# A change to a kernel

A Trainium2 kernel in raw Bass. Each change is traced through the code before it is run; then its result is given, and at the end why.

## The inputs

From the reference program:

~~~python
D_MODEL = 1024
BATCH = 1
SEQ = 512
DEPTH = 2
ATTN_HEADS = 8
ATTN_HEAD_DIM = 64
ATTN_WIDTH = ATTN_HEADS * ATTN_HEAD_DIM
IDX_HEADS = 4
IDX_HEAD_DIM = 64
MAX_TOPK = 256
Q_BLOCK = 128
HGRN_HEADS = 4
HGRN_KEY_DIM = 128
HGRN_VAL_DIM = 128
HGRN_F_WIDTH = HGRN_HEADS * HGRN_KEY_DIM
HGRN_WIDTH = HGRN_HEADS * HGRN_VAL_DIM
HGRN_CHUNK = 64
D_FF = -(-8 * D_MODEL // (3 * 256)) * 256
ROPE_THETA = 10000.0
EPS = 1e-6
IN_WIDTHS = (ATTN_WIDTH, ATTN_WIDTH, ATTN_WIDTH,
             IDX_HEADS * IDX_HEAD_DIM, IDX_HEAD_DIM, IDX_HEADS,
             HGRN_F_WIDTH, HGRN_F_WIDTH, HGRN_WIDTH, HGRN_WIDTH,
             D_MODEL, D_MODEL)
D_IN = sum(IN_WIDTHS)
DEPTH_2 = 1
N_META = 16
GRID_W = 64
HEAD_DIM = 64
A_HEADS = 8
A_KV_HEADS = 2
A_GROUP = A_HEADS // A_KV_HEADS
A_WIDTH = A_HEADS * HEAD_DIM
A_KV_WIDTH = A_KV_HEADS * HEAD_DIM
B_HEADS = 4
B_VDIM = 2 * HEAD_DIM
B_WIDTH = B_HEADS * B_VDIM
MIX_WIDTH = A_WIDTH + B_WIDTH
_drawn_inputs = setup_inputs
def setup_inputs(seed=0):
    out = dict(first_inputs(seed))
    for name, value in second_inputs(seed + 1).items():
        if name != "x":
            out[name + "_2"] = value
    return out
def setup_inputs(seed=0):
    import zlib
    import numpy as np
    out = dict(_drawn_inputs(seed))
    spreads = {}
    factors = {'norm_mix': 4.128,
     'norm_ffn': 3.59,
     'q_norm': 8.0,
     'k_norm': 8.0,
     'hgrn_norm': 8.0,
     'hgrn_lower_bound': 4.838,
     'a_q_norm_g_2': 8.0,
     'a_k_norm_g_2': 8.0,
     'b_lambda_q2_2': 21.706,
     'b_lambda_k2_2': 64.0,
     'meta_tokens_2': 3.763,
     'b_q_norm_g_2': 8.0,
     'b_k_norm_g_2': 8.0,
     'b_lambda_q1_2': 5.399,
     'b_lambda_k1_2': 8.0,
     'b_subln_g_2': 8.0,
     'ffn_norm_g_2': 8.0}
    for name, (base, spread) in spreads.items():
        noise = np.random.default_rng([zlib.crc32(name.encode()), seed]).standard_normal(out[name].shape)
        drawn = base * np.exp(spread * noise) if base else spread * noise
        out[name] = __import__('jax').numpy.asarray(drawn.astype(out[name].dtype))
    for name, factor in factors.items():
        out[name] = (out[name] * factor).astype(out[name].dtype)
    return out
~~~

## The kernel

This version passes the check below. Parts that the changes do not touch are left out, as marked.

~~~python
from contextlib import ExitStack
import numpy as np
import concourse.bass as bass
from concourse import mybir
F32 = mybir.dt.float32
F32R = mybir.dt.float32r
I32 = mybir.dt.int32
ACT = mybir.ActivationFunctionType
ALU = mybir.AluOpType
AX = mybir.AxisListType
P = 128
D = 1024
T = 512
KT = D // P
TB = T // P
LAYERS = 2
DFF = 2816
FT = DFF // P
# ... lines 19 to 40 left out
V_W = 79
META = 16
TM = T + META
L2 = LAYERS
GRID = 64
R2_NAMES = ("qa0", "qa1", "qa2", "qa3", "qb0", "qb1", "qb2", "qb3", "ka0", "kb0", "kb1", "kb2", "kb3", "mk")
C2_COSA, C2_SINA, C2_COSB, C2_SINB = (TM * i for i in range(4))
# ... lines 48 to 53 stand in the diff
    def tile(name, bank, chunk_end=True):
        tiles.append((name, bank))
        midway[0] += not chunk_end
        ready[name] = ("w_used", len(chunks)) if chunk_end else ("acc_ready", midway[0])
    def first_mixer(l):
        for i, n in enumerate(("ik", "iq0", "iq1", "q0", "q1", "q2", "q3", "k0", "k1", "k2", "k3")):
# ... lines 60 to 93 left out
    for l in range(LAYERS + 1):
        if l < L2:
            first_mixer(l)
        else:
# ... lines 98 to 104 stand in the diff
            chunks.append((l, f"u{i}"))
            tile((l, f"u{i}"), (2 * i + 1) % 4)
        for i in range(FT):
# ... lines 108 to 114 stand in the diff
        before[n], last[b] = last.get(b), n
        seq[n] = used[b]
        used[b] += not n[1].startswith(OTHERWISE)
    index = {n: i for i, n in enumerate(chunks)}
    return chunks, index, ready, bank, seq, before
# ... lines 120 to 126 left out
    before = {0: (0, 0, 0, 0, 0, 0), TB: (1, 1, 1, 0, 0, 1), 2 * TB: (2, 2, 1, 1, 1, 1)}[n]
# ... lines 128 to 132 left out
def program(nc, wst, xin, pos, cst, vec, cst2, meta, gates, out):
    chunks, index, ready, bankof, seq, before = weight_plan()
    ctx = ExitStack()
    with ctx:
# ... lines 137 to 140 left out
        x_sb = sbt("x_sb", 0, KT, T)
        h_hi = sbt("h_hi", 16, KT, T, dt=F32R)
        h_lo = sbt("h_lo", 32, KT, T, dt=F32R)
# ... lines 144 to 147 left out
        rstd = sbt("rstd", 100, T)
        kc = sbt("kc", 102, C_W)
        vecs = sbt("vecs", 106.28125, V_W)
        small = sbt("small", 106.625, 128)
        WK = 107.25
# ... lines 153 to 179 left out
        m_hi = sbt("m_hi", WK, KT, T, dt=F32R)
        m_lo = sbt("m_lo", WK + 16, KT, T, dt=F32R)
# ... lines 182 to 184 left out
        a_hi = sbt("a_hi", WK, FT, T, dt=F32R)
        a_lo = sbt("a_lo", WK + 44, FT, T, dt=F32R)
        ft = [sbt(f"ft{i}", WK + 88 + 2 * i, T) for i in range(2)]
        fs = [sbt(f"fs{i}", WK + 92 + 2 * i, T) for i in range(2)]
        sqb = [sbt(f"sqb{i}", WK + 88 + 2 * i, T) for i in range(2)]
        htb = [sbt(f"htb{i}", WK + 92 + 2 * i, T) for i in range(2)]
        ssum = sbt("ssum", WK + 96, T)
# ... lines 192 to 211 left out
        def bank(b, lo=0, n=512):
            return ps[:, 512 * b + lo:512 * b + lo + n]
        ones, ident, block, causal = (kc[:, P * i:P * i + P] for i in range(4))
        inv = kc[:, C_INV:C_INV + 1]
        eps = small[:, 127:128]
        def sem(name):
            return ctx.enter_context(nc.semaphore(name))
# ... lines 219 to 222 left out
        w_used = sem("w_used")
        acc_ready = sem("acc_ready")
        acc_free = [sem(f"acc_free{i}") for i in range(NB)]
        in_dma = sem("in_dma")
        pos_dma = sem("pos_dma")
# ... lines 228 to 233 stand in the diff
        rstd_ready = sem("rstd_ready")
        ht_ready = sem("ht_ready")
        hi_ready = sem("hi_ready")
        h_ready = sem("h_ready")
# ... lines 238 to 270 left out
        ors_ready = sem("ors_ready")
# ... lines 272 to 286 left out
        m_split = sem("m_split")
# ... lines 288 to 293 left out
        in2_dma = sem("in2_dma")
# ... lines 295 to 300 left out
        lam_exp = sem("lam_exp")
# ... lines 302 to 314 left out
        def complete(name):
            kind, value = ready[name]
            return (w_used if kind == "w_used" else acc_ready), value
# ... lines 318 to 324 stand in the diff
                eng.wait_ge(act_ready, FT * l + int(n[1:]) + 1)
            else:
# ... lines 327 to 329 left out
            def step(ins):
                n[0] += 1
                ins.then_inc(s, 1)
                return n[0]
            def after(k):
                eng.wait_ge(s, k)
            return step, after
        @blk.sync
        def _(eng):
            xt = xin.rearrange("(k p) t -> p k t", p=P)
            for i in range(4):
                eng.dma_start(x_sb[:, 2 * i:2 * i + 2, :], xt[:, 2 * i:2 * i + 2, :]).then_inc(x_dma[i], 16)
# ... lines 342 to 346 left out
            with eng.Fori(1, rounds) as r:
                for s in range(WSLOTS):
                    eng.wait_ge(w_used, r * WSLOTS + (s + 1 - WSLOTS))
                    load(r * WSLOTS + s, s)
            for c in range(rounds * WSLOTS, len(chunks)):
                eng.wait_ge(w_used, c - WSLOTS + 1)
                load(c, c % WSLOTS)
            eng.wait_ge(x_new, 16 * (LAYERS + 1))
            eng.dma_start(out.rearrange("(k p) t -> p k t", p=P), x_sb[:, :, :]).then_inc(out_dma, 16)
            eng.wait_ge(out_dma, 16)
        @blk.gpsimd
        def _(eng):
            rounds = len(chunks) // WSLOTS
            def split(c, s, landed):
# ... lines 361 to 372 left out
        def _(eng):
            step, after = chain(eng, astep)
            eng.dma_start(kc[:, :], cst).then_inc(in_dma, 16)
            eng.dma_start(vecs[:, :], vec).then_inc(in_dma, 16)
            eng.dma_start(posi[:, :], pos.to_broadcast([P, T])).then_inc(pos_dma, 16)
            lbv = [small[:, 64 + 4 * i:68 + 4 * i] for i in range(8)]
            def tables():
                eng.wait_ge(tab_done, 1)
                eng.activation(lbv[1], lbv[1], ACT.Exp).then_inc(tab_done, 1)
                eng.activation(lbv[2], lbv[2], ACT.Exp).then_inc(tab_done, 1)
                eng.wait_ge(tab_done, 4)
                eng.activation(lbv[6], lbv[6], ACT.Ln).then_inc(tab_done, 1)
# ... lines 385 to 388 left out
            def acc(name):
                eng.wait_ge(*complete(name))
# ... lines 391 to 417 stand in the diff
                    eng.dma_start(dst[odd::2, 0:w], src[1 - odd::2, 0:w]).then_inc(rot_dma[g % TURNS], 16)
            def ffn(l):
                chunk0 = index[(l, "g0")]
                def tile(r, s, first):
                    eng.wait_ge(w_used, r * 4 + (chunk0 + 2 * s + 1))
                    if not first:
                        eng.wait_ge(act_ready, r * 2 + (FT * l + s - 1))
                    b = bankof[(l, f"g{s}")]
                    eng.activation(fs[s][:, :], bank(b), ACT.Silu).then_inc(acc_free[b], 1)
                    eng.wait_ge(act_ready, r * 2 + (FT * l + s + 1))
                    eng.activation(a_hi[:, bass.ds(r * 2 + s, 1), :].rearrange("p o t -> p (o t)"), ft[s][:, :], ACT.Copy)\
                       .then_inc(act_top, 1)
# ... lines 430 to 434 left out
            def head_norm_2(r):
# ... lines 436 to 440 left out
                eng.activation(rrs2[r % 2][:, 0:w], rrs2[r % 2][:, 0:w], ACT.Exp, scale=-0.5).then_inc(rrs_ready, 1)
            for l in range(LAYERS):
# ... lines 443 to 445 left out
                for r, n in enumerate(("ik", "iq0", "iq1")):
                    a = acc((l, n))
                    if r == 0:
                        iw_rows = slice(AD, AD + IH)
                        eng.activation(iwt[iw_rows, :], a[iw_rows, :], ACT.Copy, scale=1.0 / 16).then_inc(iw_ready, 1)
# ... lines 451 to 464 left out
                def qk_square(i):
# ... lines 466 to 469 left out
                    eng.activation(rsq[i % 2][:, :], raw[r % TURNS][:, :], ACT.Square).then_inc(rsq_ready, 1)
                def qk_norm(i):
                    eng.wait_ge(rms_ready, 8 * l + i + 1)
                    dst = q_sb[:, i, :] if i < 4 else k_sb[:, i - 4, :]
                    after(step(eng.activation(dst, bank(6 + i % 2), ACT.Ln, scale=1.0 / AD, bias=eps)))
                    eng.activation(dst, dst, ACT.Exp, scale=-0.5).then_inc(rrs_ready, 1)
# ... lines 476 to 496 left out
                for h in range(AH):
                    eng.wait_ge(negm_ready, 8 * l + h + 1)
                    for b in range(TB):
                        nk = NKEYS[b]
                        eng.activation(p_sb[:, b, 0:nk], p_sb[:, b, 0:nk], ACT.Exp, scale=AD ** -0.5,
                                       bias=small[:, 4 + b:5 + b], accum_out=small[:, 8 + b:9 + b])\
                           .then_inc(p_exp, 1)
                    n = (l, f"hq{h}" if h < 4 else f"hg{h - 4}")
                    dst = hq_sb[:, h, :] if h < 4 else hg_sb[:, h - 4, :]
# ... lines 506 to 525 left out
                if l:
                    for h in range(HH):
                        k = step(eng.activation(b_sb[:, h, :], xl[0][:, h, :], ACT.Ln,
                                                scale=lbv[3][:, h:h + 1], bias=small[:, 126:127]))
# ... lines 530 to 560 left out
                eng.activation(small[:, 96:112], small_b, ACT.Exp).then_inc(et_ready, 1)
# ... lines 562 to 565 left out
                def split_y(i):
# ... lines 567 to 569 left out
                    eng.activation(h_hi[:, i, :], src, ACT.Copy).then_inc(ysp_hi, 1)
                for h in range(HH):
# ... lines 572 to 574 left out
                    eng.activation(cross[h % 2][:, :], bank(2 + 2 * (h % 2), 0, 768), ACT.Copy).then_inc(cross_taken, 1)
                    gate_step(9 + h)
                    if h == HH - 1:
                        eng.wait_ge(w_used, index[(l, "gate15")] + 1)
# ... lines 579 to 585 left out
                    eng.activation(osq[:, :], osb[:, :], ACT.Square).then_inc(osq_ready, 1)
# ... lines 587 to 592 left out
                    eng.activation(ors[:, :], ors[:, :], ACT.Exp, scale=-0.5).then_inc(ors_ready, 1)
# ... lines 594 to 612 left out
                for i in range(KT):
# ... lines 614 to 616 left out
                    eng.activation(m_hi[:, i, :], mt[i % 2][:, :], ACT.Copy).then_inc(m_top, 1)
# ... lines 618 to 625 left out
            eng.activation(sqm[:, :, :], xm[:, :, :], ACT.Square).then_inc(mm_sq, 1)
            eng.wait_ge(mm_ms, 1)
            after(step(eng.activation(small[:, 96:112], bank(7, 0, META), ACT.Ln, scale=1.0 / D, bias=eps)))
            eng.activation(small[:, 96:112], small[:, 96:112], ACT.Exp, scale=-0.5).then_inc(mm_rs, 1)
            eng.wait_ge(lam_sum, 1)
# ... lines 631 to 638 stand in the diff
                if n[1] == "mk":
                    acc(n)
                    eng.activation(kmt[0:META, :], ps[0:META, 3 * 512:3 * 512 + 5 * P], ACT.Copy).then_inc(kmt_ready, 1)
# ... lines 642 to 652 left out
                eng.activation(rsq2[r % 2][:, 0:w], raw2[r % TURNS][:, 0:w], ACT.Square).then_inc(rsq_ready, 1)
# ... lines 654 to 661 left out
            def exps(u, i):
# ... lines 663 to 666 left out
                eng.activation(pe[u % 2][:, i, :], bank(2 * (s % 2), 0, TM), ACT.Exp,
                               bias=small[:, col:col + 1], accum_out=small[:, 16 + col:17 + col])\
                   .then_inc(e2_ready, 1)
            def transposed(u, b):
# ... lines 671 to 673 left out
                if b < TB:
                    eng.activation(pt2[:, :, b * P:(b + 1) * P], bank(4 + b % 2).rearrange("p (k q) -> p k q", q=P),
                                   ACT.Copy).then_inc(t2_taken, 1)
                else:
                    eng.activation(ptm[0:META, :], bank(6)[0:META, :], ACT.Copy).then_inc(t2_taken, 1)
                if b == 1 and u > AH:
                    result_norm(u - 1 - AH)
            def result(u):
                if u < AH:
                    if u % 2:
                        eng.wait_ge(y2_ready, u + 1)
                        eng.activation(h_hi[:, u // 2, :], bank(7), ACT.Copy).then_inc(ysp_hi, 1)
# ... lines 686 to 692 left out
                eng.activation(osb2[:, :], bank(7), ACT.Copy).then_inc(y2_taken, 1)
                eng.wait_ge(y2_taken, h + 1)
                eng.activation(osq2[:, :], osb2[:, :], ACT.Square).then_inc(osq2_ready, 1)
            def result_norm(h):
                eng.wait_ge(oms2_ready, h + 1)
                after(step(eng.activation(ors2[:, :], bank(6), ACT.Ln, scale=1.0 / P, bias=eps)))
                eng.activation(ors2[:, :], ors2[:, :], ACT.Exp, scale=-0.5).then_inc(ors2_ready, 1)
            def result_split(h):
                eng.wait_ge(yb_ready, h + 1)
                eng.activation(h_hi[:, 4 + h, :], osb2[:, :], ACT.Copy).then_inc(ysp_hi, 1)
# ... lines 703 to 717 left out
        def _(eng):
# ... lines 719 to 721 left out
            step(eng.memset(eps, EPS))
            eng.wait_ge(in_dma, 32)
            step(eng.tensor_copy(bias_t[:, 0:P], causal))
            lbv = [small[:, 64 + 4 * i:68 + 4 * i] for i in range(8)]
# ... lines 726 to 745 stand in the diff
                after(step(eng.tensor_tensor(lbv[0], b0, b1, ALU.max)))
                after(step(eng.tensor_tensor(lbv[1], b0, lbv[0], ALU.subtract)))
                eng.tensor_tensor(lbv[2], b1, lbv[0], ALU.subtract).then_inc(tab_done, 1)
                eng.wait_ge(tab_done, 3)
                after(step(eng.tensor_tensor(lbv[3], lbv[1], lbv[2], ALU.add)))
# ... lines 751 to 769 left out
                for j, c in enumerate((c1, c2, c3)):
                    after(step(eng.scalar_tensor_tensor(rr[:, :] if j else rr[:, :], kk[:, :], -c,
                                                        rr[:, :] if j else ang[:, :], ALU.mult, ALU.add)))
                after(step(eng.tensor_scalar(rr[:, :], rr[:, :], float(np.pi), float(-np.pi), ALU.min, ALU.max)))
                after(step(eng.tensor_scalar(rc[:, :], rr[:, :], float(np.pi / 2), None, ALU.add)))
                after(step(eng.tensor_scalar(rr[:, :], rr[:, :], kc[:, C_SIGN:C_SIGN + 1], None, ALU.mult)))
                after(step(eng.tensor_scalar(kk[:, :], rc[:, :], float(np.pi), float(-2 * np.pi), ALU.is_gt, ALU.mult)))
# ... lines 777 to 793 stand in the diff
                    b = bankof[(l, f"g{s}")]
                    eng.wait_ge(acc_free[b], r + (seq[(l, f"g{s}")] + 1))
                    eng.wait_ge(w_used, r * 4 + (chunk0 + 2 * s + 1))
                    if not first:
                        eng.wait_ge(act_split, r * 2 + (FT * l + s - 1))
                    eng.tensor_tensor(ft[s][:, :], fs[s][:, :], bank(bankof[(l, f"u{s}")]), ALU.mult)\
                       .then_inc(act_ready, 1)
                    i = bass.ds(r * 2 + s, 1)
                    eng.wait_ge(act_top, r * 2 + (FT * l + s + 1))
                    eng.tensor_tensor(a_lo[:, i, :].rearrange("p o t -> p (o t)"), ft[s][:, :],
                                      a_hi[:, i, :].rearrange("p o t -> p (o t)").bitcast(F32), ALU.subtract)\
                       .then_inc(act_split, 1)
# ... lines 806 to 810 left out
            def meta_norm():
# ... lines 812 to 822 left out
                eng.wait_ge(lam_exp, 1)
# ... lines 824 to 877 left out
            def weights_of(u, b):
# ... lines 879 to 882 left out
                else:
                    after(step(eng.tensor_scalar(x[:, 4 + b, :], x[:, 4 + b, :], small[:, 36 + c + b:37 + c + b], None,
                                                 ALU.mult)))
                    eng.scalar_tensor_tensor(x[:, b, :], x[:, b, :], small[:, 32 + c + b:33 + c + b], x[:, 4 + b, :],
                                             ALU.mult, ALU.add).then_inc(w2_ready, 1)
            def result_of(u):
# ... lines 889 to 900 left out
                eng.tensor_tensor(h_lo[:, 4 + h, :], osb2[:, :], h_hi[:, 4 + h, :].bitcast(F32), ALU.subtract)\
                   .then_inc(ysp_lo, 1)
            for l in range(LAYERS):
                if l:
                    step(eng.tensor_copy(bias_t[:, 0:P], causal))
# ... lines 906 to 912 stand in the diff
                    i = r - 3
                    dst = iqk[:, r, :] if r < 3 else q_sb[:, i, :] if i < 4 else k_sb[:, i - 4, :]
# ... lines 915 to 932 left out
                    if r < 3:
                        rows = slice(0, AD if r == 0 else P)
                        eng.tensor_tensor(dst[rows, :], rt1[rows, :], rt2[rows, :], ALU.add).then_inc(rope_done, 1)
                    else:
                        after(step(eng.tensor_tensor(rt1[:, :], rt1[:, :], rt2[:, :], ALU.add)))
                        eng.wait_ge(rrs_ready, 8 * l + i + 1)
                        eng.tensor_tensor(dst, rt1[:, :], dst, ALU.mult).then_inc(rope_done, 1)
# ... lines 940 to 1014 left out
                for h in range(HH):
                    for t in range(TB):
                        cols = slice(t * P, (t + 1) * P)
# ... lines 1018 to 1031 left out
                def exponent(j):
# ... lines 1033 to 1035 left out
                    if j <= LEVELS:
# ... lines 1037 to 1040 left out
                        eng.tensor_tensor(xb, bb, ref, ALU.subtract).then_inc(lvd, 1)
# ... lines 1042 to 1085 left out
                def lower_y(i):
                    eng.wait_ge(ysp_hi, 8 * l + i + 1)
                    src = ya[:, i, :] if i < 4 else yh[:, i - 4, :]
                    eng.tensor_tensor(h_lo[:, i, :], src, h_hi[:, i, :].bitcast(F32), ALU.subtract).then_inc(ysp_lo, 1)
                for h in range(HH):
# ... lines 1091 to 1093 left out
                    eng.wait_ge(ors_ready, 4 * l + h + 1)
# ... lines 1095 to 1101 left out
                for i in range(KT):
# ... lines 1103 to 1106 left out
                    a = acc((l, f"ph{i}"))
                    eng.tensor_tensor(mt2[:, :], a, stage[i % 2][1][:, :], ALU.mult).then_inc(stage_used, 1)
                    taken(eng, (l, f"pa{i}"))
                    taken(eng, (l, f"ph{i}"))
                    eng.tensor_tensor(mt[i % 2][:, :], mt1[:, :], mt2[:, :], ALU.add).then_inc(m_ready, 1)
                    eng.wait_ge(m_top, 8 * l + i + 1)
# ... lines 1113 to 1124 stand in the diff
            for u in range(UNITS):
                if u == 0:
                    maxima(0, 0, TB)
# ... lines 1128 to 1130 left out
                for what, i in unit_order(u):
                    if what == "score":
                        maxima(u + 1, i, i + 1)
                    elif i + 1 < TB and u >= AH:
                        weights_of(u, i + 1)
                    if what == "turn" and i == 0 and 0 < u <= AH:
                        result_of(u - 1)
                if u > AH:
# ... lines 1139 to 1145 stand in the diff
        def _(eng):
            def begin(name):
                if before[name] is not None:
                    taken(eng, before[name])
                return bank(bankof[name])
            def product(o, w_h, w_l, x_h, x_l, first, final, tokens_stationary=False):
                terms = ((w_l, x_h), (w_h, x_l), (w_h, x_h))
                for i, (w, x) in enumerate(terms):
                    if tokens_stationary:
                        w, x = x, w
                    m = eng.matmul(o, w, x, start=first and i == 0, stop=final and i == 2)
                return m
            def weights(c, k, w=P):
                s = c % WSLOTS
                return w_hi[s][:, k * w:(k + 1) * w], w_lo[s][:, k * w:(k + 1) * w]
            def chunk(name):
                c = index[name]
                eng.wait_ge(w_ready, c + 1)
                return c
            def gemm(name, x_h=h_hi, x_l=h_lo):
                c = chunk(name)
                o = begin(name)
                for k in range(KT):
                    m = product(o, *weights(c, k), x_h[:, k, :], x_l[:, k, :], k == 0, k == KT - 1)
                m.then_inc(w_used, 1)
# ... lines 1171 to 1190 stand in the diff
                    for t in range(TB):
                        o = begin((l, f"{n}{t}")) if c4 == 0 else bank(t)
                        for j in range(2):
                            k = 2 * c4 + j
                            toks = slice(t * P, (t + 1) * P)
                            m = product(o, *weights(c, j, 512), h_hi[:, k, toks], h_lo[:, k, toks],
                                        k == 0, k == KT - 1, True)
                        if t == TB - 1:
                            m.then_inc(w_used, 1)
                        elif c4 == 3:
# ... lines 1201 to 1211 stand in the diff
                    m = eng.matmul(bank(7, 0, META), ones, sqm[:, j, :], start=j == 0, stop=j == KT - 1)
                m.then_inc(mm_ms, 1)
                eng.wait_ge(mm_rs, 1)
                eng.wait_ge(lam_in, 1)
                eng.matmul(bank(7, 64, 2), ones, small[:, 48:50], start=True, stop=True).then_inc(lam_sum, 1)
            def wide(l, i, r):
                for n in "gu":
# ... lines 1219 to 1223 left out
                    else:
                        eng.wait_ge(act_ready, r * 6 + (FT * l + i - 1))
                    for k in range(KT):
                        m = product(bank(b), *weights(c, k), h_hi[:, k, :], h_lo[:, k, :], k == 0, k == KT - 1)
                    m.then_inc(w_used, 1)
            def ffn(l):
                gemm_first([(l, n) for n in ("g0", "u0", "g1", "u1")], 2 * l + 1)
                with eng.Fori(0, (FT - 2) // 6) as r:
                    for i in range(2, 8):
                        wide(l, i, r)
# ... lines 1234 to 1240 stand in the diff
                        if i % 8 == 0:
                            c = chunk((l, f"dn{i // 8}"))
                        if n == 0:
                            eng.wait_ge(act_split, FT * l + k + 1)
                        m = product(o, *weights(c, i % 8), a_hi[:, k, :], a_lo[:, k, :], k == 0, k == FT - 1)
                        if i % 8 == 7:
                            m.then_inc(w_used, 1)
                        elif k == FT - 1:
# ... lines 1249 to 1260 stand in the diff
                else:
                    gemm_first([(l, n) for n in ("ik", "iq0", "iq1", "q0")], 2 * l)
# ... lines 1263 to 1333 left out
                def level(i):
# ... lines 1335 to 1344 left out
                    for n in range(16):
                        h, cols = n // TB, slice(n % TB * P, n % TB * P + P)
# ... lines 1347 to 1363 left out
                def o_square(h):
                    eng.wait_ge(osq_ready, 4 * l + h + 1)
                    eng.matmul(bank(6 + h % 2), ones, osq[:, :], start=True, stop=True).then_inc(oms_ready, 1)
# ... lines 1367 to 1370 left out
                for h in range(HH):
# ... lines 1372 to 1384 left out
                    if h >= 2:
                        eng.wait_ge(ors_ready, 4 * l + h - 1)
# ... lines 1387 to 1394 left out
                for i in range(KT):
# ... lines 1396 to 1398 left out
                    for half, n in enumerate(("pa", "ph")):
                        o = begin((l, f"{n}{i}"))
                        for k in range(4):
                            kk = 4 * half + k
# ... lines 1403 to 1418 stand in the diff
                c = index[name]
                for k in range(KT):
                    m = product(ps[0:META, 3 * 512 + P * i:3 * 512 + P * (i + 1)], *weights(c, k), hm_hi[:, k, :],
                                hm_lo[:, k, :], k == 0, k == KT - 1, True)
                m.then_inc(w_used, 1)
# ... lines 1424 to 1462 left out
            m.then_inc(w_used, 1)
            head_sums_2(13)
            for c4 in range(4):
                c = chunk((L2, f"vb{c4}"))
                for t in range(TB + 1):
# ... lines 1468 to 1477 left out
                    if t == TB:
                        m.then_inc(w_used, 1)
                    elif c4 == 3:
                        m.then_inc(acc_ready, 1)
# ... lines 1482 to 1525 left out
            def o_square_2(h):
                eng.wait_ge(osq2_ready, h + 1)
                eng.matmul(bank(6), ones, osq2[:, :], start=True, stop=True).then_inc(oms2_ready, 1)
# ... lines 1529 to 1545 left out
            cs = [chunk((L2, f"wo{i}")) for i in range(4)]
            for k in range(KT):
                eng.wait_ge(ysp_lo, 8 * L2 + k + 1)
                for i in range(4):
                    m = product(bank(i), *weights(cs[i], k), h_hi[:, k, :], h_lo[:, k, :], k == 0, k == KT - 1)
# ... lines 1551 to 1559 stand in the diff
    return w[:, cols].reshape(k, P, -1).transpose(1, 0, 2).reshape(P, -1)
PAIRS = np.arange(AD) // 2 + AD // 2 * (np.arange(AD) % 2)
A_ORDER = np.arange(AH * AD).reshape(2, 4, AD).transpose(1, 0, 2).reshape(-1)
def weight_stream(w_in, w_pa, w_ph, w_out, w_ffn_in, w_ffn_out, w_in_2, w_out_2, w_gate_2, w_up_2, w_down_2):
    chunks = weight_plan()[0]
    out = np.zeros((len(chunks), P, 1024), np.float32)
    off = dict(q=0, k=512, v=1024, iq=1536, ik=1792, iw=1856, hq=1860, f=2372, hv=2884, hg=3396, gate=3908,
               qa=0, ka=512, va=640, qb=768, kb=1280, vb=1792)
    for c, (l, name) in enumerate(chunks):
        kind, n = name.rstrip("0123456789"), int("0" + name.lstrip("abcdefghijklmnopqrstuvwxyz"))
        w = w_in[l] if l < L2 else w_in_2[0]
        cols = slice(P * n, P * (n + 1))
# ... lines 1572 to 1574 left out
        elif kind in ("q", "k", "iq"):
# ... lines 1576 to 1578 left out
        elif kind in ("v", "hv", "vb"):
            out[c] = tiles_of(w[2 * P * n:2 * P * (n + 1)], slice(off[kind], off[kind] + 512))
        elif kind in off:
# ... lines 1582 to 1616 left out
def constants_2():
# ... lines 1618 to 1622 left out
    rows, cols = np.floor(t / GRID).astype(np.float32), (np.arange(T) % GRID).astype(np.float32)
# ... lines 1624 to 1672 left out
~~~

## The check

Each version is built for the chip and then run in the instruction-level simulator with its race detector on. The run must end, and the outputs must be finite and agree with the reference within bounds. A version can fail by a data race, a semaphore race, a deadlock, NaN or inf, wrong values, a read of memory that it has not written, or a refusal by the build. The simulator fills memory that was never written with NaN and refuses most reads of bytes that still belong to an earlier tile.

## Change 1, to the kernel above

~~~diff
--- before.py
+++ after.py
@@ -48,6 +48,18 @@
 C2_W = 4 * TM
 R0, Q0 = 11 * LAYERS, 8 * LAYERS
 OTHERWISE = ("wo", "dn", "ph", "u")
+HALF = T // 2
+HALVES = (slice(0, HALF), slice(HALF, T))
+def tail(l, kind):
+    return (6, 7) if kind == "wo" else (7,) if l < L2 else ()
+def halves_before(l, kind):
+    return 3 * l + (2 if kind == "dn" else 0)
+def split_squares(n):
+    return (6, 7) if n % 2 else (7,)
+def squares_before(n):
+    return sum(KT + len(split_squares(m)) for m in range(n))
+def sums_before(n):
+    return sum(KT - 3 + len(split_squares(m)) for m in range(n))
 GATE_STEPS = [[0, 1]] + [[2], [3], [4], [5], [6], [7], [8, 9], [10, 11]] + [[12], [13], [14], [15]]
 def weight_plan():
     chunks, tiles, ready, midway = [], [], {}, [0]
@@ -98,7 +110,13 @@
             second_mixer(l)
         for i in range(KT):
             chunks.append((l, f"wo{i}"))
-            tile((l, f"wo{i}"), i % 4)
+            if i < 6:
+                tile((l, f"wo{i}"), i % 4 + (4 if l < L2 and i < 4 else 0))
+        for i in tail(l, "wo"):
+            tile((l, f"wo{i}"), i % 4, False)
+        for i in tail(l, "wo"):
+            tile((l, f"wo{i}b"), i - 2)
+            ready[(l, f"wo{i}b")] = ("w_used", len(chunks) - 7 + i)
         for i in range(FT):
             chunks.append((l, f"g{i}"))
             tile((l, f"g{i}"), (2 * i) % 4)
@@ -108,7 +126,9 @@
             chunks.append((l, f"dn{i}"))
             for n in range(KT):
                 if (n * FT + FT - 1) // 8 == i:
-                    tile((l, f"dn{n}"), n % 4, (n * FT + FT) % 8 == 0)
+                    tile((l, f"dn{n}"), n % 4, (n * FT + FT) % 8 == 0 and n not in tail(l, "dn"))
+        for n in tail(l, "dn"):
+            tile((l, f"dn{n}b"), n - 2)
     bank = dict(tiles)
     seq, before, last, used = {}, {}, {}, [0] * NB
     for n, b in tiles:
@@ -228,6 +248,7 @@
         x_dma = [sem(f"x_dma{i}") for i in range(4)]
         tab_done = sem("tab_done")
         x_new = sem("x_new")
+        x_half = sem("x_half")
         sq_ready = sem("sq_ready")
         sum_done = sem("sum_done")
         ms_done = sem("ms_done")
@@ -318,7 +339,11 @@
         def taken(eng, name):
             l, n = name
             if n.startswith(("wo", "dn")):
-                eng.wait_ge(x_new, 8 * (2 * l + (n[0] == "d")) + int(n[2:]) + 1)
+                kind, i = n[:2], int(n[2])
+                if i in tail(l, kind) and n[-1] != "b":
+                    eng.wait_ge(x_half, halves_before(l, kind) + tail(l, kind).index(i) + 1)
+                else:
+                    eng.wait_ge(x_new, 8 * (2 * l + (kind == "dn")) + i + 1)
             elif n.startswith("ph"):
                 eng.wait_ge(stage_used, 8 * l + int(n[2:]) + 1)
             elif n.startswith("u"):
@@ -391,27 +416,42 @@
                 return bank(bankof[name])
             def free(ins, name):
                 ins.then_inc(acc_free[bankof[name]], 1)
+            def square(n, j, half=None):
+                kind, l = ("wo", n // 2) if n % 2 else ("dn", n // 2 - 1)
+                if not n:
+                    if j % 2 == 0:
+                        eng.wait_ge(x_dma[j // 2], 16)
+                elif half == 0:
+                    eng.wait_ge(x_half, halves_before(l, kind) + tail(l, kind).index(j) + 1)
+                else:
+                    eng.wait_ge(x_new, 8 * (n - 1) + j + 1)
+                if j >= 3 and not half:
+                    eng.wait_ge(sum_done, sums_before(n) + j - 2)
+                dst = sqb[j % 2] if j else ssum
+                cols = slice(0, T) if half is None else HALVES[half]
+                eng.activation(dst[:, cols], x_sb[:, j, cols], ACT.Square).then_inc(sq_ready, 1)
             def squares(n):
                 for j in range(KT):
-                    if n:
-                        eng.wait_ge(x_new, 8 * (n - 1) + j + 1)
-                    elif j % 2 == 0:
-                        eng.wait_ge(x_dma[j // 2], 16)
-                    if j >= 3:
-                        eng.wait_ge(sum_done, 6 * n + j - 2)
-                    dst = sqb[j % 2] if j else ssum
-                    eng.activation(dst[:, :], x_sb[:, j, :], ACT.Square).then_inc(sq_ready, 1)
+                    if j not in split_squares(n):
+                        square(n, j)
             def norm(n):
                 squares(n)
                 eng.preload_act_table_set(LN_EXP)
                 normalise(n)
             def normalise(n):
-                eng.wait_ge(ms_done, n + 1)
-                after(step(eng.activation(rstd[:, :], bank(6), ACT.Ln, scale=1.0 / D, bias=eps)))
-                eng.activation(rstd[:, :], rstd[:, :], ACT.Exp, scale=-0.5).then_inc(rstd_ready, 1)
-                for j in range(KT):
-                    eng.wait_ge(ht_ready, 8 * n + j + 1)
-                    eng.activation(h_hi[:, j, :], htb[j % 2][:, :], ACT.Copy).then_inc(hi_ready, 1)
+                for j in split_squares(n):
+                    square(n, j, 0)
+                for half, cols in enumerate(HALVES):
+                    eng.wait_ge(ms_done, 2 * n + half + 1)
+                    after(step(eng.activation(rstd[:, cols], bank(6 + half, 0, HALF), ACT.Ln, scale=1.0 / D, bias=eps)))
+                    eng.activation(rstd[:, cols], rstd[:, cols], ACT.Exp, scale=-0.5).then_inc(rstd_ready, 1)
+                    for j in range(KT):
+                        if half == 0 and j == 3 and 6 in split_squares(n):
+                            square(n, 6, 1)
+                        if half == 0 and j == 5:
+                            square(n, 7, 1)
+                        eng.wait_ge(ht_ready, 16 * n + 8 * half + j + 1)
+                        eng.activation(h_hi[:, j, cols], htb[j % 2][:, cols], ACT.Copy).then_inc(hi_ready, 1)
             def exchange(g, src, w=T):
                 dst = (rot if g < R0 else rot2)[g % TURNS]
                 for odd in range(2):
@@ -631,8 +671,8 @@
             eng.activation(small[:, 50:52], bank(7, 64, 2), ACT.Exp).then_inc(lam_exp, 1)
             squares(2 * L2)
             eng.preload_act_table_set(LN_EXP)
+            normalise(2 * L2)
             eng.dma_start(kc2[:, :], cst2).then_inc(in2_dma, 16)
-            normalise(2 * L2)
             for r in range(len(R2_NAMES)):
                 n = (L2, R2_NAMES[r])
                 w = 5 * META if n[1] == "mk" else T
@@ -726,20 +766,24 @@
             def acc(name):
                 eng.wait_ge(*complete(name))
                 return bank(bankof[name])
-            def norm(n):
+            def norm(n, between={}):
                 g = V_NORM + 8 * n
-                eng.wait_ge(rstd_ready, n + 1)
-                for j in range(KT + 1):
-                    if j < KT:
-                        if j >= 2:
-                            eng.wait_ge(h_ready, 8 * n + j - 1)
-                        eng.scalar_tensor_tensor(htb[j % 2][:, :], x_sb[:, j, :], vecs[:, g + j:g + j + 1],
-                                                 rstd[:, :], ALU.mult, ALU.mult).then_inc(ht_ready, 1)
-                    if j:
-                        i = j - 1
-                        eng.wait_ge(hi_ready, 8 * n + i + 1)
-                        eng.tensor_tensor(h_lo[:, i, :], htb[i % 2][:, :], h_hi[:, i, :].bitcast(F32),
-                                          ALU.subtract).then_inc(h_ready, 1)
+                for half, cols in enumerate(HALVES):
+                    eng.wait_ge(rstd_ready, 2 * n + half + 1)
+                    done = 16 * n + 8 * half
+                    for j in range(KT + 1):
+                        if j < KT:
+                            if j >= 2:
+                                eng.wait_ge(h_ready, done + j - 1)
+                            eng.scalar_tensor_tensor(htb[j % 2][:, cols], x_sb[:, j, cols], vecs[:, g + j:g + j + 1],
+                                                     rstd[:, cols], ALU.mult, ALU.mult).then_inc(ht_ready, 1)
+                        if j:
+                            i = j - 1
+                            eng.wait_ge(hi_ready, done + i + 1)
+                            eng.tensor_tensor(h_lo[:, i, cols], htb[i % 2][:, cols], h_hi[:, i, cols].bitcast(F32),
+                                              ALU.subtract).then_inc(h_ready, 1)
+                        if half == 0 and j in between:
+                            between[j]()
             def tables():
                 lbv = [small[:, 64 + 4 * i:68 + 4 * i] for i in range(8)]
                 b0, b1 = vecs[:, V_LB:V_LB + 4], vecs[:, V_LB + 4:V_LB + 8]
@@ -777,17 +821,36 @@
                 after(step(eng.tensor_tensor(rc[:, :], rc[:, :], kk[:, :], ALU.add)))
                 eng.tensor_scalar(rc[:, :], rc[:, :], float(np.pi), float(-np.pi), ALU.min, ALU.max).then_inc(tab_done, 1)
                 eng.wait_ge(tab_done, 8)
-            def add_square(n, j):
-                eng.wait_ge(sq_ready, 8 * n + j + 1)
+            def add_square(n, j, half=None):
+                done = sums_before(n)
+                eng.wait_ge(sq_ready, squares_before(n) + j + 1 + (len(split_squares(n)) if half else 0))
                 if j >= 2:
-                    eng.wait_ge(sum_done, 6 * n + j - 1)
-                eng.tensor_tensor(ssum[:, :], ssum[:, :], sqb[j % 2][:, :], ALU.add).then_inc(sum_done, 1)
+                    eng.wait_ge(sum_done, done + j - 1)
+                cols = slice(0, T) if half is None else HALVES[half]
+                eng.tensor_tensor(ssum[:, cols], ssum[:, cols], sqb[j % 2][:, cols], ALU.add).then_inc(sum_done, 1)
+            def residual(l, kind, i, half=None):
+                a = acc((l, f"{kind}{i}" + ("b" if half else "")))
+                if half is None:
+                    eng.tensor_tensor(x_sb[:, i, :], x_sb[:, i, :], a, ALU.add).then_inc(x_new, 1)
+                else:
+                    x = x_sb[:, i, HALVES[half]]
+                    eng.tensor_tensor(x, x, a[:, 0:HALF], ALU.add).then_inc(x_new if half else x_half, 1)
             def add_residual(n, l, kind):
+                split = tail(l, kind)
                 for i in range(KT):
-                    a = acc((l, f"{kind}{i}"))
-                    eng.tensor_tensor(x_sb[:, i, :], x_sb[:, i, :], a, ALU.add).then_inc(x_new, 1)
-                    if i >= 2 and n < 2 * L2 + 1:
+                    if i in split:
+                        add_square(n + 1, i - 1, 0 if i - 1 in split else None)
+                    residual(l, kind, i, 0 if i in split else None)
+                    if i >= 2 and i not in split and split:
                         add_square(n + 1, i - 1)
+            def second_halves(n, l, kind):
+                def six():
+                    residual(l, kind, 6, 1)
+                def seven():
+                    if 6 in tail(l, kind):
+                        add_square(n + 1, 6, 1)
+                    residual(l, kind, 7, 1)
+                return {2: six, 4: seven} if 6 in tail(l, kind) else {4: seven}
             def ffn(l):
                 chunk0 = index[(l, "u0")]
                 def tile(r, s, first):
@@ -906,7 +969,7 @@
                 else:
                     for j in range(1, KT - 1):
                         add_square(0, j)
-                norm(2 * l)
+                norm(2 * l, second_halves(2 * l - 1, l - 1, "dn") if l else {})
                 if l == 0:
                     tables()
                 def rope(r):
@@ -1113,12 +1176,12 @@
                     eng.tensor_tensor(m_lo[:, i, :], mt[i % 2][:, :], m_hi[:, i, :].bitcast(F32), ALU.subtract)\
                        .then_inc(m_split, 1)
                 add_residual(2 * l, l, "wo")
-                norm(2 * l + 1)
+                norm(2 * l + 1, second_halves(2 * l, l, "wo"))
                 ffn(l)
                 if l == LAYERS - 1:
                     meta_norm()
                 add_residual(2 * l + 1, l, "dn")
-            norm(2 * L2)
+            norm(2 * L2, second_halves(2 * L2 - 1, L2 - 1, "dn"))
             eng.wait_ge(in2_dma, 32)
             for r in range(len(R2_NAMES)):
                 rope_2(r)
@@ -1139,7 +1202,7 @@
                     result_of(u - 1)
             result_of(UNITS - 1)
             add_residual(2 * L2, L2, "wo")
-            norm(2 * L2 + 1)
+            norm(2 * L2 + 1, second_halves(2 * L2, L2, "wo"))
             ffn(L2)
             add_residual(2 * L2 + 1, L2, "dn")
         @blk.tensor
@@ -1171,20 +1234,28 @@
             def gemm_first(names, n):
                 cs = [chunk(x) for x in names]
                 os = [begin(x) for x in names]
-                eng.wait_ge(hi_ready, 8 * n + 1)
-                for c, o in zip(cs, os):
-                    w_h, w_l = weights(c, 0)
-                    eng.matmul(o, w_l, h_hi[:, 0, :], start=True, stop=False)
-                    eng.matmul(o, w_h, h_hi[:, 0, :], start=False, stop=False)
-                eng.wait_ge(h_ready, 8 * n + 1)
-                for c, o in zip(cs, os):
-                    eng.matmul(o, weights(c, 0)[0], h_lo[:, 0, :], start=False, stop=False)
-                for k in range(1, KT):
-                    eng.wait_ge(h_ready, 8 * n + k + 1)
-                    for c, o in zip(cs, os):
-                        m = product(o, *weights(c, k), h_hi[:, k, :], h_lo[:, k, :], False, k == KT - 1)
-                        if k == KT - 1:
-                            m.then_inc(w_used, 1)
+                for half, cols in enumerate(HALVES):
+                    for k in range(KT):
+                        if half == 0 and k == 4:
+                            mean_square(n, 1)
+                        eng.wait_ge(h_ready, 16 * n + 8 * half + k + 1)
+                        for c, o in zip(cs, os):
+                            m = product(o[:, cols], *weights(c, k), h_hi[:, k, cols], h_lo[:, k, cols],
+                                        k == 0, k == KT - 1)
+                            if half and k == KT - 1:
+                                m.then_inc(w_used, 1)
+            def project_out(l, x_h, x_l):
+                for i in (4, 5):
+                    gemm((l, f"wo{i}"), x_h, x_l)
+                cs = [chunk((l, f"wo{i}")) for i in tail(l, "wo")]
+                for half, cols in enumerate(HALVES):
+                    for c, i in zip(cs, tail(l, "wo")):
+                        o = begin((l, f"wo{i}" + ("b" if half else "")))[:, 0:HALF]
+                        for k in range(KT):
+                            m = product(o, *weights(c, k), x_h[:, k, cols], x_l[:, k, cols], k == 0, k == KT - 1)
+                        m.then_inc(w_used if half else acc_ready, 1)
+                        if half and i == 6:
+                            mean_square(2 * l + 1, 0)
             def gemm_tokens(l, n, then=None):
                 for c4 in range(4):
                     c = chunk((l, f"{n}{c4}"))
@@ -1201,11 +1272,15 @@
                             m.then_inc(acc_ready, 1)
                     if then:
                         then(c4)
-            def mean_square(n):
-                eng.wait_ge(sum_done, 6 * (n + 1))
-                eng.matmul(bank(6), ones, ssum[:, :], start=True, stop=False)
-                eng.wait_ge(sq_ready, 8 * (n + 1))
-                eng.matmul(bank(6), ones, sqb[1][:, :], start=False, stop=True).then_inc(ms_done, 1)
+            def mean_square(n, half):
+                cols, split = HALVES[half], len(split_squares(n))
+                if half and n == 2 * L2:
+                    eng.wait_ge(lam_exp, 1)
+                o = bank(6 + half, 0, HALF)
+                eng.wait_ge(sum_done, sums_before(n) + 5 + (split if half else max(1, split - 1)))
+                eng.matmul(o, ones, ssum[:, cols], start=True, stop=False)
+                eng.wait_ge(sq_ready, squares_before(n) + KT + (split if half else 0))
+                eng.matmul(o, ones, sqb[1][:, cols], start=False, stop=True).then_inc(ms_done, 1)
             def meta_sums():
                 eng.wait_ge(mm_sq, 1)
                 for j in range(KT):
@@ -1234,7 +1309,7 @@
                 for i in range(2 + (FT - 2) // 6 * 6, FT):
                     gemm((l, f"g{i}"))
                     gemm((l, f"u{i}"))
-                for n in range(KT):
+                for n in range(KT - len(tail(l, "dn"))):
                     o = begin((l, f"dn{n}"))
                     for k in range(FT):
                         i = n * FT + k
@@ -1249,12 +1324,23 @@
                             m.then_inc(acc_ready, 1)
                     if n == 0 and l == LAYERS - 1:
                         meta_sums()
-                if l < L2:
-                    mean_square(2 * l + 2)
+                for n in tail(l, "dn"):
+                    for half, cols in enumerate(HALVES):
+                        o = begin((l, f"dn{n}" + ("b" if half else "")))[:, 0:HALF]
+                        for k in range(FT):
+                            i = n * FT + k
+                            c = index[(l, f"dn{i // 8}")] if half else chunk((l, f"dn{i // 8}"))
+                            if half and k == FT // 2:
+                                mean_square(2 * l + 2, 0)
+                            m = product(o, *weights(c, i % 8), a_hi[:, k, cols], a_lo[:, k, cols], k == 0, k == FT - 1)
+                            if half and i % 8 == 7:
+                                m.then_inc(w_used, 1)
+                        if not half:
+                            m.then_inc(acc_ready, 1)
             for l in range(LAYERS):
                 if l == 0:
                     eng.wait_ge(in_dma, 32)
-                    mean_square(0)
+                    mean_square(0, 0)
                     gemm_first([(l, "ik")], 0)
                     for n in ("iq0", "iq1", "q0"):
                         gemm((l, n))
@@ -1403,16 +1489,16 @@
                             eng.wait_ge(ysp_lo, 8 * l + kk + 1)
                             m = product(o, *weights(c, kk), h_hi[:, kk, :], h_lo[:, kk, :], k == 0, k == 3)
                         m.then_inc(w_used if half else acc_ready, 1)
-                for i in range(KT):
-                    c = chunk((l, f"wo{i}"))
-                    o = begin((l, f"wo{i}"))
-                    for k in range(KT):
-                        if i == 0:
-                            eng.wait_ge(m_split, 8 * l + k + 1)
+                cs = [chunk((l, f"wo{i}")) for i in range(4)]
+                eng.wait_ge(ors_ready, 4 * (l + 1))
+                os = [begin((l, f"wo{i}")) for i in range(4)]
+                for k in range(KT):
+                    eng.wait_ge(m_split, 8 * l + k + 1)
+                    for c, o in zip(cs, os):
                         m = product(o, *weights(c, k), m_hi[:, k, :], m_lo[:, k, :], k == 0, k == KT - 1)
-                    m.then_inc(w_used, 1)
-                eng.wait_ge(ors_ready, 4 * (l + 1))
-                mean_square(2 * l + 1)
+                        if k == KT - 1:
+                            m.then_inc(w_used, 1)
+                project_out(l, m_hi, m_lo)
                 ffn(l)
             gemm_first([(L2, f"qa{i}") for i in range(4)], 2 * L2)
             def meta_keys(i, name):
@@ -1551,9 +1637,7 @@
                     if k == KT - 1:
                         m.then_inc(w_used, 1)
             eng.wait_ge(ors2_ready, HH)
-            for i in range(4, KT):
-                gemm((L2, f"wo{i}"))
-            mean_square(2 * L2 + 1)
+            project_out(L2, h_hi, h_lo)
             ffn(L2)
 def tiles_of(w, cols):
     k = w.shape[0] // P
~~~

### Trace

**Step 1, inventory.**
- Helpers: `tail`, `halves_before`, `split_squares`, `squares_before`, `sums_before`.
- `weight_plan`: wo0..3 move to banks 4..7 for l<2, wo4/5 use 0/1, wo6/7 use 2/3 for their first half. wo6b/7b use 4/5. dn7 (l<2) uses bank 3 and dn7b uses 5.
- New semaphore `x_half`; `taken` knows the halves.
- ACT: `square`, `squares`, `normalise` by column halves; `sq_ready`, `ms_done`, `rstd_ready`, `hi_ready` counts change. The `kc2` DMA moves below `normalise(2 * L2)`.
- DVE: `norm` by halves with `between`; `add_square`, `residual`, `second_halves`.
- PE: `gemm_first` by halves, `project_out`, `mean_square(n, half)` in banks 6/7, the dn tail, and wo0..3 interleaved over k.

**Step 2, square counts.** Even n: squares 0..6 give 7, 7h0 gives 8, 7h1 gives 9. Odd n: 0..5 give 6, 6h0 7, 7h0 8, 6h1 9, 7h1 10. `squares_before` adds 8+1 or 8+2, which agrees. `add_square(n, 6, 0)` waits for 7 and `add_square(n, 6, 1)` for 6+1+2 = 9, which is exactly 6h1. `mean_square` waits for 8, then 9 or 10.

**Step 3, sum counts.** Even n has adds 1..6, six of them. Odd n has 1..5, 6h0, 6h1, seven; `sums_before` gives 5+1 and 5+2. Half 0 waits for 5+max(1, split-1) = 6 in both cases; half 1 for 6 or 7. Could square 7h0 overwrite `sqb[1]` too early? It waits for sum 5, the add of square 5. Square 6h0 waits for sum 4. The second halves touch columns whose whole-row reader was already waited for.

**Step 4, x_new and x_half.** `x_half` gains 2 at wo and 1 at dn per layer: wo of l gives 3l+1, 3l+2, and dn gives 3l+3, as `halves_before` says. `x_new` order is 0..5, 6b, 7b, or 0..6, 7b; eight per phase. Six phases give 48, and the output wait is 16*(LAYERS+1) = 48. In the last dn phase `tail` is empty, so there are eight whole residuals and no squares.

**Step 5, deadlock of ACT, DVE and PE at odd n.** PE: wo6, wo7, wo6b, then `mean_square(n, 0)`. That needs sum 6 and square 8, which need 7h0's residual, and wo7 is already signalled by `acc_ready`. Then wo7b. ACT copies j=0,1,2, then square(6,1) needs `six()`, run by DVE after its j=2 trip, which needs only `hi_ready` for i=1. DVE j=4 needs the copy of j=3, issued after square(6,1). `seven()` needs square 9, already issued. ACT copies j=4, then square(7,1) needs `seven()`. PE waits `h_ready` for k=0..3 before `mean_square(n, 1)`, and DVE supplies k=3 in trip j=4. No cycle. At n = 2 and n = 4 only `seven` is present, with the same order. At n=0, DMA waits for rows 6/7 are covered at j=6.

**Step 6, ready values.** After wo7's append, wo6b gets len-1 and wo7b len, matching `w_used` after chunks wo6 and wo7. The `acc_ready` order wo6, wo7 is the PE's order. dn7 is named at chunk 21, with `acc_ready`. dn7b gets len, and half 1 raises `w_used` at i=159, 167, 175, ending chunks 19, 20, 21. Three chunks held at once is fewer than the four that `gemm_first` holds.

**Step 7, banks.** g0,u0,g1,u1 use 0..3 and follow wo4, wo5, wo6, wo7; `taken` waits `x_new`, `x_new`, `x_half`, `x_half`, each the reader of that bank. wo6b in 4 follows wo0 for l<2. `mean_square` into bank 6 (wo2) and bank 7 (wo3) comes after ACT squares 2 and 3, which waited for those residuals; `sum_done`, whose adds waited for `sq_ready`, carries that. wo2/wo3 over the `ors` banks 6/7: `eng.wait_ge(ors_ready, 4 * (l + 1))` now stands before the begins. Banks 4/5 held `cross`; the ph products already waited for `ysp_lo` of every head. The intermediate lines are left out, as is the value of `NB`, which must cover banks 4..7.

Bank 7 at n=4: the meta sums and lambda are read by ACT before `lam_exp`, and `mean_square` half 1 waits for it.

**Step 8, accumulation bits.** The PSUM page of the Trainium skill says that a first matmul clears bits of the whole 2 KiB bank and leaves data. In `gemm_first`, half 1's start clears half 0's bits only after half 0's k=7, with nothing left to add there. The four wo groups lie in different banks. This is sound.

**Step 9, h_hi reused at L2.** ACT writes `h_hi[:, j, 0:256]` once `ms_done` for half 0 arrives, while PE may run wo7b on `x_h[:, k, cols]`, columns 256..511. wo6, wo7 and wo4/5 precede the mean square in PE order. Half 1's writes need `mean_square(5, 1)`, issued after wo7b. Disjoint, then ordered.

**Step 10, same-engine reads.** DVE half 1 reads `x_sb[:, 6:8, 256:]` after `rstd_ready`, which descends from squares that waited on `x_new`. `rstd` Ln to Exp is held by `after(step(...))`. `htb` j=0,1 of half 1 writes other columns. `fs`/`ft` reuse follows g's `w_used`, after every `h_ready`.

**Step 11, work that now overlaps dn7b.** PE reads `a_hi/a_lo[:, k, 256:512]` after `add_residual` returns. The `kc2` DMA would have started in that window; now it follows `normalise(4)`, whose half 1 needs `mean_square(4, 1)`, after dn7b. At l=1 DVE runs `step(eng.tensor_copy(bias_t[:, 0:P], causal))` before `norm(2)`. Is `bias_t` over `a_hi` or `a_lo`? Its refresh per layer suggests a shared place, yet its address is left out. The copy is 512 bytes per partition; a place starting on a 2 KiB row of `a` would meet only half-0 columns, whose reads ended before `acc_ready` of dn7. Only an offset in the second KiB would race. The printed lines do not show one.

**Step 12, operands.** `residual` has one PSUM input, 256 fp32 wide for a half; Square and Copy need no special table set, since cheap functions are filler in every set by the ScalarE page of the Trainium skill.

**Step 13, weighing.** No printed line gives a fault. The riskiest new access is ACT's write of `h_hi` half 0 beside wo7b at L2, closed by the column slice `x_h[:, k, cols]` and by `mean_square` standing after wo6b. What remains is the unseen address of `bias_t`, which would give a data race. The forecast is a pass.

Verdict before the run: it passes the check (chance of passing: 73 in 100).

### Result

The version passed the check. It also gave the right result on a Trainium2 chip.

## Why change 1 passed

A near version failed with a data race:

~~~text
RaceCondition: Single-core race (core 0)
WRITE(kc2_147) without proper synchronization with prior op READ(a_hi_132) which is PE instruction #7356, but this WRITE is only synchronized with PE instructions through #7353. The current op is SDMA packets on HWDGE queue of Activation (qActDynamicHW) engines 0,1,2,3,4,5,6,7,8,9,10,11,12,13,14,15 (#114 on engine 0).
Prior Instruction I-12651 :  PE Matmult out=[dt.float32@ps_set+1536:[[4096, 128], [1, 256]]] in=[dt.float32r@a_hi_132_set:[[11264, 128], [1, 256]], dt.float32r@w_hi3_67_set+256:[[1024, 128], [1, 128]]] start_tensor_calc=False stop_tensor_calc=False tile_size=(128, 128) tile_position=(0, 0) 
[cut]
~~~

From that version to this one:

~~~diff
--- before.py
+++ after.py
@@ -672,6 +672,6 @@
             squares(2 * L2)
             eng.preload_act_table_set(LN_EXP)
+            normalise(2 * L2)
             eng.dma_start(kc2[:, :], cst2).then_inc(in2_dma, 16)
-            normalise(2 * L2)
             for r in range(len(R2_NAMES)):
                 n = (L2, R2_NAMES[r])
~~~

The easiest break is the `kc2` load. The message's overlap check shows that `kc2` shares bytes with `a_hi`; their full layout is not printed. In the near version the DMA stands between `squares(2 * L2)` and `normalise(2 * L2)`. `squares(4)` covers j 0 to 6, so its last `x_new` wait proves only that dn6 is finished. The message agrees: the write is ordered through PE #7353, while #7356 still reads `a_hi`. That read goes to `ps_set+1536`, which is bank 3, 256 wide, with `w_hi3` at 256. This is the third product of dn7's first half at k = 0 (i = 154, 154 % 8 = 2).

Here `normalise(2 * L2)` runs first. Its second half waits `eng.wait_ge(ms_done, 2 * n + half + 1)`, 10 for n = 4. The tenth increment comes from `mean_square(n, 1)` in `gemm_first`, which PE issues after all of dn7 and dn7b. The TensorE page says matmuls complete in program order, so every `a_hi` and `a_lo` read is over before ACT issues the DMA. The deciding rule, from the code and the message: against another engine's instructions, a DMA on the ACT queue has only the orderings that ACT has waited for. `eng.wait_ge(in2_dma, 32)` still holds the rope reads until the load lands.

The trace in hindsight. The forecast was right. Step 11 decided it: it placed the `kc2` DMA beside dn7b and closed it with `mean_square(4, 1)`; the message shows dn7's first half was exposed too. Step 11 is false in "Only an offset in the second KiB would race": 512 bytes starting at byte 768 of a row reach byte 1280, so such a start would also race. Its layout of `bias_t` rested on left-out lines; the pass leaves no reported race there. Step 12 stretched the ScalarE page, which names relu, copy, identity and abs as filler, not Square. Step 7 rested on left-out bank uses and `NB`. Step 13 ranked `h_hi` above the `kc2` load.

To carry over. When a change splits the last tile of a phase into halves, recheck each DMA that overwrites that phase's operands: its issuing engine must have waited on something that follows the last matmul that reads the overwritten bytes, which may belong to the last half and not to the last whole tile.
